# A change to a kernel

A Trainium2 kernel in Tile. Each change is traced through the code before it is run; then its result is given, and at the end why.

## The inputs

From the reference program:

~~~python
D_MODEL = 2048
BATCH = 1
SEQ = 256
DEPTH = 1
SSM_HEAD_DIM = 64
SSM_HEADS = D_MODEL // SSM_HEAD_DIM
D_SSM = SSM_HEADS * SSM_HEAD_DIM
SSM_GROUPS = 8
HEADS_PER_GROUP = SSM_HEADS // SSM_GROUPS
D_STATE = 128
CONV_WIDTH = 4
SSD_CHUNK = 128
D_XBC = D_SSM + 2 * SSM_GROUPS * D_STATE
ATT_HEAD_DIM = 128
ATT_HEADS = D_MODEL // ATT_HEAD_DIM
D_ATT = ATT_HEADS * ATT_HEAD_DIM
DILATION_PAIRS = ((128, 1), (512, 4), (2048, 16))
ATT_BLOCK = 128
D_MIX = D_SSM + D_ATT
IN_SPLITS = (D_SSM,
             D_SSM + D_XBC,
             D_SSM + D_XBC + SSM_HEADS,
             D_SSM + D_XBC + SSM_HEADS + D_ATT,
             D_SSM + D_XBC + SSM_HEADS + 2 * D_ATT)
D_IN_PROJ = D_SSM + D_XBC + SSM_HEADS + 3 * D_ATT
D_FF = 4 * D_MODEL
EPS = 1e-6
kernel_name = "hymba_ssd_dilated_swa_sqrelu"
_drawn_inputs = setup_inputs
def setup_inputs(seed: int = 0) -> dict:
    key = jax.random.key(seed)
    ks = jax.random.split(key, 16)
    L = DEPTH
    def gain(k, n):
        return 1.0 + 0.1 * jax.random.normal(k, (L, n), jnp.float32)
    dt0 = jnp.exp(jax.random.uniform(ks[5], (L, SSM_HEADS), jnp.float32,
                                     math.log(1e-3), math.log(1e-1)))
    dt_bias = dt0 + jnp.log(-jnp.expm1(-dt0))
    return {
        "x": jax.random.normal(ks[0], (BATCH, SEQ, D_MODEL), jnp.float32),
        "norm_mix_pre": gain(ks[1], D_MODEL),
        "w_in": jax.random.normal(ks[2], (L, D_MODEL, D_IN_PROJ), jnp.float32) * D_MODEL ** -0.5,
        "conv_w": jax.random.normal(ks[3], (L, CONV_WIDTH, D_XBC), jnp.float32) * CONV_WIDTH ** -0.5,
        "conv_b": 0.01 * jax.random.normal(ks[4], (L, D_XBC), jnp.float32),
        "dt_bias": dt_bias,
        "a_log": jnp.log(jax.random.uniform(ks[6], (L, SSM_HEADS), jnp.float32, 1.0, 16.0)),
        "d_skip": gain(ks[7], SSM_HEADS),
        "ssm_norm_w": gain(ks[8], D_SSM),
        "w_out": jax.random.normal(ks[9], (L, D_MIX, D_MODEL), jnp.float32) * D_MIX ** -0.5,
        "norm_mix_post": gain(ks[10], D_MODEL),
        "norm_mlp_pre": gain(ks[11], D_MODEL),
        "w_up": jax.random.normal(ks[12], (L, D_MODEL, D_FF), jnp.float32) * D_MODEL ** -0.5,
        "w_down": jax.random.normal(ks[13], (L, D_FF, D_MODEL), jnp.float32) * D_FF ** -0.5,
        "norm_mlp_post": gain(ks[14], D_MODEL),
    }
def setup_inputs(seed=0):
    import zlib
    import numpy as np
    out = dict(_drawn_inputs(seed))
    spreads = {}
    factors = {'conv_b': 5.587}
    for name, (base, spread) in spreads.items():
        noise = np.random.default_rng([zlib.crc32(name.encode()), seed]).standard_normal(out[name].shape)
        drawn = base * np.exp(spread * noise) if base else spread * noise
        out[name] = __import__('jax').numpy.asarray(drawn.astype(out[name].dtype))
    for name, factor in factors.items():
        out[name] = (out[name] * factor).astype(out[name].dtype)
    return out
~~~

## The kernel

This version passes the check below. Parts that the changes do not touch are left out, as marked.

~~~python
from collections import deque
from contextlib import ExitStack
import numpy as np
import concourse.bass as bass
import concourse.tile as tile
from concourse import mybir
from concourse._compat import with_exitstack
F32 = mybir.dt.float32
F32R = mybir.dt.float32r
BF16 = mybir.dt.bfloat16
AF = mybir.ActivationFunctionType
ALU = mybir.AluOpType
P = 128
S = 256
D = 2048
NT = S // P
NK = D // P
DSSM = 2048
NG = 8
HPG = 4
HD = 64
NST = 128
NH = 16
DH = 128
DFF = 8192
EPS = 1e-6
COL_Z = 0
COL_X = DSSM
COL_B = COL_X + DSSM
COL_C = COL_B + NG * NST
COL_DT = COL_C + NG * NST
COL_Q = COL_DT + 32
COL_K = COL_Q + NH * DH
COL_V = COL_K + NH * DH
NB = 512
KB = 2
MASKED = -1.0e30
PAIRS = ((128, 1), (512, 4), (2048, 16))
AHEAD = 1_000_000
BUFS = 5
EARLY = 5
LATE = 3
WARM = 6
STAY = 4
EIGHT = 8
FINE = 4
# ... lines 47 to 53 left out
    def ln_count(q, k):
        d = q[:, None] - k[None, :]
        n = sum(((d >= 0) & (d <= w) & (d % r == 0)).astype(np.int64) for w, r in PAIRS)
        return np.where(n > 0, np.log(np.maximum(n, 1)), MASKED)
# ... lines 58 to 61 left out
def hymba_layer(ctx: ExitStack, tc: tile.TileContext, x, norm_mix_pre, w_in, conv_w, conv_b, dt_bias, a_log,
# ... lines 63 to 65 left out
    w_in, w_out, w_up, w_down = w_in[0], w_out[0], w_up[0], w_down[0]
    xt = x[0].rearrange("(t p) d -> p t d", p=P)
    ot = out[0].rearrange("(t p) d -> p t d", p=P)
    cp = ctx.enter_context(tc.tile_pool(name="cp", bufs=1))
    edge = ctx.enter_context(tc.tile_pool(name="edge", bufs=1, side="right"))
    edge.tile([P, 120], F32, name="edge_r")
    wp = ctx.enter_context(tc.tile_pool(name="wp", bufs=1))
    pacc = ctx.enter_context(tc.tile_pool(name="pacc", bufs=6, space=bass.MemoryType.PSUM))
    psm = ctx.enter_context(tc.tile_pool(name="psm", bufs=2, space=bass.MemoryType.PSUM))
    dram = ctx.enter_context(tc.tile_pool(name="dram", bufs=1, space=bass.MemoryType.DRAM))
    qp = ctx.enter_context(tc.tile_pool(name="qp", bufs=NK // 4))
    ma = ctx.enter_context(tc.tile_pool(name="ma", bufs=4))
    us = []
    def quad(shape, dtype=F32R):
        return qp.tile(shape, dtype, name="q", tag="q")
    def oct_(pool, shape, dtype=F32R):
        return pool.tile(shape, dtype, name="m", tag="m")
    def new_u():
        us[:] = [quad([P, 4, 2, S]) for _ in range(NK // 4)]
    def u(k):
        return us[k // 4][:, k % 4]
    new_u()
    mix = [tuple(oct_(ma, [P, EIGHT, S]) for _ in range(2)) for _ in range(2)]
    def part(k):
        return *mix[k // EIGHT], k % EIGHT
    cst = cp.tile([P, consts.shape[1]], F32, name="cst")
# ... lines 92 to 96 left out
    ones = cp.tile([P, P], F32, name="ones")
    half = cp.tile([P, 16], F32, name="half")
    cp.tile([P, 80], F32, name="edge_l")
    def bank():
        return pacc.tile([P, NB], F32, name="acc")
    def psmall():
        return psm.tile([P, NB], F32, name="ps")
    def rsqrt_mean(dst, sums, n):
        m = cp.tile(list(sums.shape), F32, name="rm", bufs=2)
        nc.vector.tensor_scalar(m, sums, 1.0 / n, EPS, op0=ALU.mult, op1=ALU.add)
        nc.gpsimd.tensor_tensor(dst, m, half[:, :sums.shape[1]], op=ALU.pow)
    def split(hi, lo, src, scale=None):
        if scale is None:
            return (nc.scalar.activation(hi, src, AF.Copy),
                    nc.vector.tensor_tensor(lo, src, hi.bitcast(F32), op=ALU.subtract))
        return (nc.scalar.activation(hi, src, AF.Copy, scale=scale),
                nc.vector.scalar_tensor_tensor(lo, src, scale, hi.bitcast(F32), op0=ALU.mult, op1=ALU.subtract))
    def fetch(src, k0, c0, step=KB, into=None):
        raw = wp.tile([P, KB, NB], F32, name="raw", bufs=4) if into is None else into
        for j in range(0, KB, step):
            rs = slice((k0 + j) * P, (k0 + j + step) * P)
            nc.sync.dma_start(raw[:, j:j + step], src[rs, c0:c0 + NB].rearrange("(k p) n -> p k n", p=P))
        return raw
    def parts():
        return [wp.tile([P, KB, NB], F32R, name=n, bufs=BUFS) for n in ("hi", "lo")]
    behind = []
    def weights(src, k0, c0, fetch=fetch):
        with tc.high_priority(offset=AHEAD):
            raw = fetch(src, k0, c0)
            hi, lo = parts()
            with ExitStack() as order:
                while behind:
                    order.enter_context(tc.issue_after(behind.pop().ins))
                split(hi, lo, raw)
        return hi, lo
    waiting = deque()
    def pump(n=1):
        for _ in range(n):
            if waiting:
                work = waiting.popleft()
                if next(work, work) is not work:
                    waiting.append(work)
    def drain():
        while waiting:
            pump()
    def row_tiles(src, c0, ks, acc, acts, first=True, last=True, lag=0, at_end=None, pumps=1, fetch=fetch):
        held = {}
        n = len(ks)
        for i in range(n + lag):
# ... lines 146 to 160 left out
            pump(pumps)
    def gemm_tokens(src, c0, acts, nk, lag=0, at_end=None, pumps=1):
        acc = [bank() for _ in range(NT)]
        row_tiles(src, c0, range(nk // KB), acc, acts, True, True, lag, at_end, pumps)
        return acc
    def features():
        return [bank().rearrange("p (b s) -> p b s", b=2) for _ in range(4)]
    def products(acc, hi, lo, k0, order):
        for f, j in order:
            nc.tensor.matmul(acc[f], hi[:, j, f * P:(f + 1) * P], u(k0 + j), start=k0 + j == 0, stop=False,
                             skip_group_check=True)
        for f, j in order:
            nc.tensor.matmul(acc[f][:, 0], lo[:, j, f * P:(f + 1) * P], u(k0 + j)[:, 0], start=False,
                             stop=k0 + j == NK - 1, skip_group_check=True)
    def gemm_features(src, c0):
        acc = features()
        for k0 in range(0, NK, KB):
            hi, lo = weights(src, k0, c0)
            edges = k0 in (0, NK - KB)
            for fs in [(f,) for f in range(4)] if edges else [range(4)]:
                products(acc, hi, lo, k0, [(f, j) for f in fs for j in range(KB)])
            pump()
        return acc
    def added(dst, acc):
        with tc.high_priority(offset=AHEAD):
            for f, a in enumerate(acc):
                nc.scalar.activation(dst[:, f], a[:, 1], AF.Copy)
                nc.vector.tensor_tensor(dst[:, f], a[:, 0], dst[:, f], op=ALU.add)
    def act_u(k):
        t = us[k // 4]
        return t[:, :, 0], t[:, :, 1], k % 4
    sq1 = cp.tile([P, NT, 4], F32, name="sq1")
    rstd = cp.tile([P, NT], F32, name="rstd")
    par = cp.tile([P, P], F32, name="par")
    cw = cp.tile([P, 4, 32], F32, name="cw")
    bias_b = cp.tile([P, 32], F32, name="bias_b")
    a_b = cp.tile([P, 32], F32, name="a_b")
    skip_b = cp.tile([P, 32], F32, name="skip_b")
# ... lines 199 to 202 left out
    xp = xp_.enter_context(tc.tile_pool(name="xp", bufs=1, side="right", reuse_waits="tile"))
    xs0 = xp.tile([P, NT, D], F32, name="xs0")
    pre = xp.tile([16, P], F32, name="pre")
    rows = xp.tile([64, P], F32, name="rows")
    crow = xp.tile([P, P], F32, name="crow")
    def warm(n):
        p = psmall()
        for _ in range(n):
            nc.tensor.matmul(p[:, 0:P], ones, ones, start=True, stop=True)
    def load_x(k0):
        cs = slice(k0 * P, (k0 + KB) * P)
        nc.sync.dma_start(xs0[:, :, cs], xt[:, :, cs])
    def load_parameters():
        for r, src in enumerate((norm_mlp_pre, ssm_norm_w)):
            nc.sync.dma_start(rows[16 * r:16 * r + 16], src[0].rearrange("(k p) -> k p", p=P))
        nc.sync.dma_start(rows[32:64], conv_b[0].rearrange("(k p) -> k p", p=P))
        nc.sync.dma_start(crow, conv_w[0].rearrange("w (k p) -> (w k) p", p=P))
        nc.sync.dma_start(cst[:, P:], consts[:, P:])
        for dst, src in ((bias_b, dt_bias), (a_b, a_log), (skip_b, d_skip)):
            nc.sync.dma_start(dst, src[0].partition_broadcast(P))
    def turn_parameters():
        q = psmall()
        nc.tensor.transpose(q[:, 0:64], rows, ident[0:64, 0:64])
        nc.tensor.transpose(q[:, P:2 * P], crow, ident)
        nc.vector.tensor_copy(par[:, 16:80], q[:, 0:64])
        nc.vector.tensor_copy(cw.rearrange("p a b -> p (a b)"), q[:, P:2 * P])
    spare = [bank() for _ in range(2)]
    def turn_x(k0):
        q = [psmall() for _ in range(KB)] if k0 % (2 * KB) else spare
        for f in range(KB):
            for t in range(NT):
                ks = slice((k0 + f) * P, (k0 + f + 1) * P)
                nc.tensor.transpose(q[f][:, t * P:(t + 1) * P], xs0[:, t, ks], ident)
        return q
    def split_x(k0, q, f):
        return split(u(k0 + f)[:, 0], u(k0 + f)[:, 1], q[f][:, :S], w_pre[:, k0 + f:k0 + f + 1])
    def squares(i):
        c, t = divmod(i, NT)
        junk = xp.tile([P, NB], BF16, name="junk", bufs=2)
        nc.scalar.activation(junk, xs0[:, t, c * NB:(c + 1) * NB], AF.Square, accum_out=sq1[:, t, c:c + 1])
    def first_block():
        acc = features()
        raws = {}
        def load(k0):
            raws[k0] = fetch(w_in, k0, COL_B, step=1 if k0 < FINE else KB)
        def part(k0, hi, lo, js):
            split(hi[:, js], lo[:, js], raws[k0][:, js])
# ... lines 250 to 286 left out
    with tc.high_priority(offset=2 * AHEAD), tc.manual_schedule():
# ... lines 288 to 295 left out
    sq = cp.tile([P, NT], F32, name="sq")
    nc.vector.tensor_reduce(sq, sq1, axis=mybir.AxisListType.X, op=ALU.add)
    rsqrt_mean(rstd, sq, D)
    def over_partitions(dst, col):
        p = psmall()
        for t in range(NT):
            dg = cp.tile([P, P], F32, name="dg", bufs=2)
            nc.vector.tensor_scalar(dg, ident, col[:, t:t + 1], None, op0=ALU.mult)
            nc.tensor.matmul(p[:, t * P:(t + 1) * P], ones, dg, start=True, stop=True)
        nc.vector.tensor_copy(dst, p[:, :S])
    rbc = cp.tile([P, S], F32, name="rbc")
    over_partitions(rbc, rstd)
    rbq = cp.tile([P, S], F32, name="rbq")
    nc.vector.tensor_scalar(rbq, rbc, DH ** -0.5, None, op0=ALU.mult)
    mid = ExitStack()
    mp = mid.enter_context(tc.tile_pool(name="mp", bufs=1))
    ssd = ExitStack()
    sp1 = ssd.enter_context(tc.tile_pool(name="sp1", bufs=1, side="right", reuse_waits="tile"))
    dt = cp.tile([P, NT, 32], F32, name="dt")
    dA = cp.tile([P, NT, 32], F32, name="dA")
    acs = cp.tile([P, NT, 32], F32, name="acs")
    eacs = cp.tile([P, 32], F32, name="eacs")
    toend = cp.tile([P, 32], F32, name="toend")
    acs_d = dram.tile([32, S], F32, name="acs_d")
    def steps():
        raw = sp1.tile([P, NK, 32], F32, name="raw_dt")
        nc.scalar.dma_start(raw, w_in[:, COL_DT:COL_DT + 32].rearrange("(k p) n -> p k n", p=P))
        wdt = sp1.tile([P, NK, 64], F32R, name="wdt")
        split(wdt[:, :, 0:32], wdt[:, :, 32:64], raw)
        yield
        yield
        acc = psmall()
        for k in range(NK):
            nc.tensor.matmul(acc[:64, :S], wdt[:, k], u(k)[:, 0], start=k == 0, stop=False)
            nc.tensor.matmul(acc[:64, :S], wdt[:, k], u(k)[:, 1], start=False, stop=k == NK - 1)
        both = sp1.tile([64, S], F32, name="both")
        nc.vector.tensor_copy(both, acc[:64, :S])
        yield
        p = psmall()
        for t in range(NT):
            nc.tensor.matmul(p[:, t * 32:(t + 1) * 32], both[:, t * P:(t + 1) * P], two[:64], start=True, stop=True)
        y = sp1.tile([P, NT, 32], F32, name="dt_y")
        for t in range(NT):
            nc.vector.scalar_tensor_tensor(y[:, t], p[:, t * 32:(t + 1) * 32], rstd[:, t:t + 1], bias_b,
                                           op0=ALU.mult, op1=ALU.add)
        e = sp1.tile([P, NT, 32], F32, name="dt_e")
        nc.vector.scalar_tensor_tensor(e, y, -1.0, y, op0=ALU.mult, op1=ALU.min)
        nc.scalar.activation(e, e, AF.Exp)
        r = sp1.tile([P, NT, 32], F32, name="dt_r")
        nc.vector.tensor_scalar(r, e, 2.0, None, op0=ALU.add)
        nc.vector.reciprocal(r, r)
        s = sp1.tile([P, NT, 32], F32, name="dt_s")
        nc.vector.tensor_mul(s, e, r)
        q = sp1.tile([P, NT, 32], F32, name="dt_q")
        nc.vector.tensor_mul(q, s, s)
        h = sp1.tile([P, NT, 32], F32, name="dt_h")
# ... lines 352 to 356 left out
        ea = sp1.tile([P, 32], F32, name="dt_a")
# ... lines 358 to 364 left out
        for t in range(NT):
            nc.tensor.matmul(p[:, t * 32:(t + 1) * 32], triu, dA[:, t], start=True, stop=True)
        nc.tensor.matmul(p[:, 64:96], ones, dA[:, 0], start=True, stop=True)
        nc.vector.tensor_copy(acs.rearrange("p t h -> p (t h)"), p[:, 0:64])
        nc.scalar.activation(eacs, acs[:, 1], AF.Exp)
# ... lines 370 to 372 left out
        for t in range(NT):
            nc.tensor.matmul(p[:32, t * P:(t + 1) * P], dA[:, t], triu, start=True, stop=True)
        rowed = sp1.tile([32, S], F32, name="rowed")
        nc.vector.tensor_copy(rowed, p[:32, :S])
        nc.scalar.dma_start(acs_d, rowed)
    def conv_block(c0, ft0, acc=None):
        acc = acc or gemm_features(w_in, c0)
        dst = mp.tile([P, 4, S], F32, name="cT", bufs=5)
        for b in range(2):
            added(dst[:, 2 * b:2 * b + 2], acc[2 * b:2 * b + 2])
        for b in range(2):
            pad = sp1.tile([P, 2, S + 3], F32, name="pad", bufs=2)
            nc.gpsimd.memset(pad[:, :, 0:3], 0.0)
            nc.vector.tensor_tensor(pad[:, :, 3:], dst[:, 2 * b:2 * b + 2], rbc[:, None, :].to_broadcast([P, 2, S]),
                                    op=ALU.mult)
            for f in range(2):
                ft = ft0 + 2 * b + f
                d = dst[:, 2 * b + f]
                nc.vector.tensor_scalar(d, pad[:, f, 3:], cw[:, 3, ft:ft + 1], None, op0=ALU.mult)
                for w in (2, 1, 0):
                    nc.vector.scalar_tensor_tensor(d, pad[:, f, w:w + S], cw[:, w, ft:ft + 1], d,
                                                   op0=ALU.mult, op1=ALU.add)
                nc.scalar.activation(d, d, AF.Silu, bias=cb[:, ft:ft + 1])
        return dst
    def gate_block(c0):
        acc = gemm_tokens(w_in, c0, act_u, NK)
        dst = mp.tile([P, NT, NB], F32, name="tk", bufs=3)
        for t in range(NT):
            nc.scalar.activation(dst[:, t], acc[t], AF.Silu, scale=rstd[:, t:t + 1])
        return dst
    def ssd_group(sp, g, bT, cT, xT, z):
        hs = slice(HPG * g, HPG * (g + 1))
        bc = sp.tile([P, HPG, S], F32, name="bc")
        nc.scalar.dma_start(bc, acs_d[hs].partition_broadcast(P))
        p = psmall()
        for c in range(NT):
            cs = slice(c * P, (c + 1) * P)
            nc.tensor.matmul(p[:, cs], bT[:, cs], cT[:, cs], start=True, stop=True)
        nc.tensor.transpose(p[:, S:S + P], bT[:, 0:P], ident)
        cbm = sp.tile([P, NT, P], F32, name="cbm")
        nc.vector.tensor_tensor(cbm, p[:, :S].rearrange("p (c i) -> p c i", c=NT),
                                triu[:, None, :].to_broadcast([P, NT, P]), op=ALU.mult)
        bn = sp.tile([P, P], F32, name="bn")
        nc.vector.tensor_copy(bn, p[:, S:S + P])
# ... lines 417 to 420 left out
        xs = sp.tile([P, NT, HPG, HD], F32, name="xs")
        nc.scalar.activation(xs.rearrange("p c r d -> p c (r d)"), p, AF.Copy)
        xdt = sp.tile([P, NT, HPG, HD], F32, name="xdt")
        for c in range(NT):
            nc.vector.tensor_tensor(xdt[:, c], xs[:, c], dt[:, c, hs, None].to_broadcast([P, HPG, HD]), op=ALU.mult)
        xdd = sp.tile([P, HPG, HD], F32, name="xdd")
        nc.gpsimd.tensor_tensor(xdd, xdt[:, 0], toend[:, hs, None].to_broadcast([P, HPG, HD]), op=ALU.mult)
        for c in range(NT):
            nc.gpsimd.tensor_tensor(xs[:, c], xs[:, c], skip_b[:, hs, None].to_broadcast([P, HPG, HD]), op=ALU.mult)
        yield
        for c in range(NT):
            m = bc[:, :, c * P:(c + 1) * P]
            for r in range(HPG):
                h = HPG * g + r
                nc.vector.tensor_scalar(m[:, r], m[:, r], acs[:, c, h:h + 1], 0.0, op0=ALU.subtract, op1=ALU.min)
            nc.scalar.activation(m, m, AF.Exp)
            nc.vector.tensor_tensor(m, m, cbm[:, c, None, :].to_broadcast([P, HPG, P]), op=ALU.mult)
        p = psmall()
        nc.tensor.matmul(p[:, :S], bn, xdd.rearrange("p r d -> p (r d)"), start=True, stop=True)
        st = sp.tile([P, HPG * HD], F32, name="st")
        nc.vector.tensor_copy(st, p[:, :S])
        yield
        nc.tensor.matmul(p[:, S:], cT[:, P:], st, start=True, stop=True)
        yo = sp.tile([P, HPG, HD], F32, name="yo")
        nc.vector.tensor_tensor(yo, p[:, S:].rearrange("p (r d) -> p r d", r=HPG),
                                eacs[:, hs, None].to_broadcast([P, HPG, HD]), op=ALU.mult)
        nc.gpsimd.tensor_tensor(xs[:, 1], xs[:, 1], yo, op=ALU.add)
        p = psmall().rearrange("p (c r d) -> p c r d", c=NT, r=HPG)
        for c in range(NT):
            for r in range(HPG):
                nc.tensor.matmul(p[:, c, r], bc[:, r, c * P:(c + 1) * P], xdt[:, c, r], start=True, stop=True)
        yg = sp.tile([P, NT, HPG * HD], F32, name="yg")
        nc.vector.tensor_tensor(yg, p.rearrange("p c r d -> p c (r d)"), xs.rearrange("p c r d -> p c (r d)"),
                                op=ALU.add)
        nc.vector.tensor_tensor(yg, yg, z, op=ALU.mult)
        gs = sp.tile([P, NT], F32, name="gs")
        for c in range(NT):
            junk = sp.tile([P, HPG * HD], BF16, name="gj")
            nc.scalar.activation(junk, yg[:, c], AF.Square, accum_out=gs[:, c:c + 1])
        gr = sp.tile([P, NT], F32, name="gr")
# ... lines 461 to 474 left out
    sp = ssd.enter_context(tc.tile_pool(name="sp", bufs=2, side="right", reuse_waits="tile"))
    for hb in range(2):
        bT = conv_block(COL_B + hb * NB, 16 + 4 * hb, first if hb == 0 else None)
        if hb == 0:
            waiting.append(steps())
# ... lines 480 to 487 left out
    def attention(ap, h, qT, kT, v):
        s = psmall()
        nc.tensor.matmul(s[:, 0:P], qT[:, 0:P], kT[:, 0:P], start=True, stop=True)
        nc.tensor.matmul(s[:, P:3 * P], qT[:, P:], kT, start=True, stop=True)
        sm = ap.tile([P, 3 * P], F32, name="sm", bufs=3)
        mx = ap.tile([P, 2], F32, name="mx", bufs=3)
        den = ap.tile([P, 2], F32, name="den", bufs=3)
        spans = ((slice(0, P), m0), (slice(P, 3 * P), m1))
        for t, (cs, mk) in enumerate(spans):
            nc.vector.tensor_tensor_reduce(sm[:, cs], s[:, cs], mk, op0=ALU.add, op1=ALU.min, scale=-1.0,
                                           scalar=3.0e38, accum_out=mx[:, t:t + 1])
            nc.scalar.activation(sm[:, cs], sm[:, cs], AF.Exp, bias=mx[:, t:t + 1], scale=-1.0,
                                 accum_out=den[:, t:t + 1])
        nc.vector.reciprocal(den, den)
        for t, (cs, mk) in enumerate(spans):
            nc.vector.tensor_scalar(sm[:, cs], sm[:, cs], den[:, t:t + 1], None, op0=ALU.mult)
        yield
        p = psmall()
# ... lines 506 to 508 left out
        pT = ap.tile([P, 3 * P], F32, name="pT", bufs=3)
        nc.scalar.activation(pT, p[:, :3 * P], AF.Copy)
        yield
        o = psmall()
        nc.tensor.matmul(o[:, :S], v[:, 0], pT[:, :S], start=True, stop=False)
        nc.tensor.matmul(o[:, P:S], v[:, 1], pT[:, S:], start=False, stop=True)
        h_, l_, i = part(NH + h)
        split(h_[:, i], l_[:, i], o[:, :S])
    def queries(c0, scale):
        acc = gemm_features(w_in, c0)
        dst = mp.tile([P, 4, S], F32, name="cT", bufs=5)
        for b in range(2):
            d = dst[:, 2 * b:2 * b + 2]
            added(d, acc[2 * b:2 * b + 2])
            nc.vector.tensor_tensor(d, d, scale[:, None, :].to_broadcast([P, 2, S]), op=ALU.mult)
        return dst
    for hb in range(4):
        qT = queries(COL_Q + hb * NB, rbq)
        kT = queries(COL_K + hb * NB, rbc)
        if hb == 0:
            drain()
            ssd.close()
            mb = ctx.enter_context(tc.tile_pool(name="mb", bufs=4, side="right", reuse_waits="tile"))
            mix.extend(tuple(oct_(mb, [P, EIGHT, S]) for _ in range(2)) for _ in range(2))
            ap_ = ExitStack()
            ap = ap_.enter_context(tc.tile_pool(name="ap", bufs=2, side="right", reuse_waits="tile"))
        acc = gemm_tokens(w_in, COL_V + hb * NB, act_u, NK)
        v = mp.tile([P, NT, NB], F32, name="tk", bufs=3)
# ... lines 537 to 540 left out
    ssq = cp.tile([P, NT, 4], F32, name="ssq")
    ssh = cp.tile([P, NT, 4], F32, name="ssh")
    rm = cp.tile([P, NT], F32, name="rmix")
    rmlp = cp.tile([P, NT], F32, name="rmlp")
    rff = cp.tile([P, NT], F32, name="rff")
    def columns(n):
        return slice(n * NB, (n + 1) * NB)
    acc = [bank() for _ in range(2 * NT)]
    for k in range(EARLY):
        for b in range(2):
            row_tiles(w_out, b * NB, [k], acc[b::2], part, k == 0, False, pumps=2 if k < 2 else 1)
    assert not waiting
    ap_.close()
    mid.close()
    pp = ctx.enter_context(tc.tile_pool(name="pp", bufs=1, reuse_waits="tile"))
    turns = {"raw": 0, "hl": 0}
    def raw_tile():
        turns["raw"] += 1
        if turns["raw"] % 3:
            return wp.tile([P, KB, NB], F32, name="raw", bufs=4)
        return pp.tile([P, KB, NB], F32, name="raw_p", bufs=2)
    def hl_tiles():
        turns["hl"] += 1
        if turns["hl"] % (BUFS + 1):
            return parts()
        return [pp.tile([P, KB, NB], F32R, name=n) for n in ("hi_p", "lo_p")]
    def strip(dtype=F32):
        return pp.tile([P, NB], dtype, name="uu", tag="uu", bufs=2)
    def quarters(t):
        return t.rearrange("p (i s) -> p i s", s=P)
    class Mix:
        def __init__(self, k):
            self.k = k
        def ready(self):
            pass
        def block(self, j, t):
            h_, l_, r = part(self.k * KB + j)
            return tuple(v[:, r, t * P:(t + 1) * P] for v in (h_, l_))
        def whole(self):
            h_, l_, r = part(self.k * KB)
            return tuple(v[:, r:r + KB].bitcast(F32).rearrange("p j (t s) -> p j t s", t=NT) for v in (h_, l_))
        kept = {}
        room = []
        def two(self):
            return quad([P, 2, 2, 4, P])
        def tile(self):
            if not self.room:
                two = self.two()
                self.room.extend(two[:, i] for i in (1, 0))
            return self.room.pop()
        def source(self):
            a = strip()
            h_, l_ = self.whole()
            nc.vector.tensor_tensor(a.rearrange("p (j t s) -> p j t s", j=KB, t=NT), h_, l_, op=ALU.add)
            return quarters(a)
        def sums(self):
            if self.k not in self.kept:
                a, c = self.source(), quarters(strip())
                nc.vector.tensor_tensor(c[:, 0:2], a[:, 0::3], a[:, 1:2].to_broadcast([P, 2, P]), op=ALU.subtract)
                nc.vector.tensor_tensor(c[:, 2], a[:, 0], c[:, 1], op=ALU.add)
                nc.vector.tensor_tensor(c[:, 3], a[:, 2], c[:, 2], op=ALU.subtract)
                d = self.tile()
                split(d[:, 0], d[:, 1], c)
                self.kept[self.k] = d
            self.d = self.kept[self.k]
        def summed(self, i):
            return self.d[:, 0, i], self.d[:, 1, i]
    class Pre(Mix):
        kept = {}
        room = []
        def block(self, j, t):
            v = u(self.k * KB + j)
            return tuple(v[:, i, t * P:(t + 1) * P] for i in range(2))
        def whole(self):
            r = self.k * KB % 4
            v = us[self.k * KB // 4][:, r:r + KB].bitcast(F32)
            return tuple(v[:, :, i].rearrange("p j (t s) -> p j t s", t=NT) for i in range(2))
        def two(self):
            return oct_(ma, [P, 2, 2, 4, P])
    hid = []
    class Hidden(Mix):
        def raw(self):
            r = self.k * KB % EIGHT
            return hid[self.k * KB // EIGHT][:, r:r + KB]
        split_ = {}
        def ready(self):
            if self.k % 2 == 0 or self.k - 1 not in self.split_:
                v = quad([P, 2, 4, S])
                r = self.k // 2 * 4 % EIGHT
                split(v[:, 0], v[:, 1], hid[self.k // 2 * 4 // EIGHT][:, r:r + 4])
                self.split_[self.k // 2 * 2] = v
            self.v = self.split_[self.k // 2 * 2]
            if self.k % 2:
                del self.split_[self.k - 1]
        def block(self, j, t):
            return tuple(self.v[:, i, self.k % 2 * KB + j, t * P:(t + 1) * P] for i in range(2))
        def source(self):
            return self.raw().rearrange("p j (t s) -> p (j t) s", t=NT)
        room = []
        def sums(self):
            self.kept = {}
            super().sums()
    def aside():
        return [pp.tile([P, 3, NB], F32R, name=n) for n in ("xh", "xl")]
    class Group:
        def __init__(self, src, n, acts, by_seven):
            self.src, self.n, self.acts, self.by_seven = src, n, acts, by_seven
        def fetch(self):
            self.raw = [raw_tile() for _ in range(KB)]
            self.hl = [None, None]
            cs = slice(self.n * NB, (self.n + 2) * NB)
            for j in (1, 0) if self.by_seven else (0, 1):
                k = self.acts.k * KB + j
                nc.sync.dma_start(self.raw[j].rearrange("p b n -> p (b n)"), self.src[k * P:(k + 1) * P, cs])
        def add(self):
            if not self.by_seven:
                return
            self.x = pp.tile([P, 3, NB], F32, name="xr")
            (a0, b0), (a1, b1) = ((r[:, 0], r[:, 1]) for r in self.raw)
            e0, s, t4 = (self.x[:, i] for i in range(3))
            for dst, p, q in ((e0, a0, b0), (s, b0, b1), (b0, e0, b1), (t4, b0, a1)):
                nc.vector.tensor_tensor(dst, p, q, op=ALU.add)
        def part(self, j, tiles):
            self.hl[j] = tiles
            split(*tiles, self.raw[j])
        def divide(self):
            self.acts.ready()
            for j in (1, 0) if self.by_seven else (0, 1):
                if self.hl[j] is None:
                    self.part(j, hl_tiles())
            if self.by_seven:
                self.xhl = aside()
                split(*self.xhl, self.x)
        def plain(self, acc, first=False, last=False, ts=(0, 1), bs=(0, 1)):
            for j in range(KB):
                hi, lo = self.hl[j]
                for t in ts:
                    a_h, a_l = self.acts.block(j, t)
                    for b in bs:
                        a = acc[b + 2 * t]
                        nc.tensor.matmul(a, a_h, hi[:, b], start=first and j == 0, stop=False)
                        nc.tensor.matmul(a, a_h, lo[:, b], start=False, stop=False)
                        nc.tensor.matmul(a, a_l, hi[:, b], start=False, stop=last and j == KB - 1)
        def seven(self, acc, more, first, last):
            block, summed = self.acts.block, self.acts.summed
            (a0, e1), (a1, b1) = ([[v[:, b] for v in hl] for b in range(2)] for hl in self.hl)
            e0, s, t4 = ([v[:, i] for v in self.xhl] for i in range(3))
            for dst, (a_h, a_l), (hi, lo), own in (
                    (acc[0], block(1, 0), a1, False), (acc[1], summed(3), b1, False),
                    (more[0], block(0, 0), a0, True), (more[2], summed(2), e1, True),
                    (more[1], summed(1), e0, True), (more[3], summed(0), s, True), (acc[2], block(1, 1), t4, False)):
                nc.tensor.matmul(dst, a_h, hi, start=own and first, stop=False)
                nc.tensor.matmul(dst, a_h, lo, start=False, stop=False)
                nc.tensor.matmul(dst, a_l, hi, start=False, stop=own and last)
    groups = []
    def plan(src, n, kind, order):
        first = len(groups)
        groups.extend(Group(src, n, kind(abs(k)), by_seven) for k, by_seven in order)
        return range(first, len(groups))
    def order_of(ks, by_seven):
        return [(k, k in by_seven) for k in ks]
    at = {"fetch": 0, "add": 0, "sums": 0, "divide": 0}
    def advance(to, sums=True):
        with tc.high_priority(offset=AHEAD):
            for what, last in (("fetch", to + 2), ("divide", to), ("add", to + 1), ("sums", to + 1)):
                while at[what] <= min(last, len(groups) - 1):
                    g = groups[at[what]]
                    if what == "divide" and at["add"] == at["divide"]:
                        g.add()
                        at["add"] += 1
                    if what == "sums":
                        if g.by_seven:
                            g.acts.sums()
                    else:
                        getattr(g, what)()
                    at[what] += 1
    def run(unit, acc, more, combine=None, hooks={}, to=None, started=False):
        sevens = [i for i in unit if groups[i].by_seven]
        for i in unit[:to]:
            advance(i + 2)
            if i in sevens:
                groups[i].seven(acc, more, i == sevens[0], i == sevens[-1])
            else:
                groups[i].plain(acc, first=i == unit[0] and not started, last=i == unit[-1])
            if sevens and i == sevens[-1]:
                combine(more)
            if i - unit[0] in hooks:
                hooks[i - unit[0]]()
    def combined(r):
        def combine(more):
            u_ = strip()
            nc.scalar.activation(r[0, 0], more[0], AF.Copy)
            nc.vector.tensor_tensor(u_, r[0, 0], more[2], op=ALU.subtract)
            nc.vector.tensor_tensor(r[1, 0], more[3], u_, op=ALU.add)
            nc.vector.tensor_tensor(r[0, 1], more[1], u_, op=ALU.add)
            nc.vector.tensor_tensor(r[1, 1], more[3], r[0, 1], op=ALU.add)
        return combine
    def final(r, acc, t, b):
        nc.vector.tensor_tensor(r[t, b], acc[b + 2 * t], r[t, b], op=ALU.subtract if b else ALU.add)
    def four():
        return {(t, b): pp.tile([P, NB], F32, name="r", bufs=4) for t in range(NT) for b in range(2)}
    def squared(r, acc, t, b, n):
        nc.scalar.activation(acc[b + 2 * t], r, AF.Square, accum_out=ssq[:, t, n:n + 1])
    def weighted(r, n):
        nc.vector.tensor_mul(r, r, wpost[:, n])
    def some_of(t):
        v = cp.tile([P, 1], F32, name="some", bufs=4)
        nc.vector.tensor_scalar(v, ssq[:, t, 0:1], ssq[:, t, 1:2], D * EPS, op0=ALU.add, op1=ALU.add)
        return v
    def scale_of(dst, t, some):
        v = cp.tile([P, 1], F32, name="mean", bufs=2)
        nc.vector.tensor_scalar(v, ssq[:, t, 2:3], some, None, op0=ALU.add)
        m = cp.tile([P, 1], F32, name="mean", bufs=2)
        nc.vector.tensor_scalar(m, ssq[:, t, 3:4], v, 1.0 / D, op0=ALU.add, op1=ALU.mult)
        nc.gpsimd.tensor_tensor(dst[:, t:t + 1], m, half[:, 0:1], op=ALU.pow)
    def load_wpost(pool, src):
        w = oct_(pool, [P, 4, NB], F32)
        nc.gpsimd.dma_start(w.rearrange("p n c -> p (n c)"), src[0].partition_broadcast(P))
        return w
    wo0 = plan(w_out, 0, Mix, order_of(range(EARLY, 16), (6, 9, 12)))
    wo1 = plan(w_out, 2, Mix, order_of((0, 1, 6, 2, 4, 3, 9, 5, 12, 7, 8, 10, 11, 13, 14, 15), (6, 4, 9, 12, 8)))
    up = [plan(w_up, 2 * n, Pre,
               order_of(range(8), ()) if n == 0 else
               order_of((0, 1, 3, 2, 5, 4, 7, 6), (3, 5, 7)) if n < 7 else
               order_of((0, 1, 3, 2, 5, 4, 6, 7), (3, 5))) for n in range(8)]
    down = [plan(w_down, 2 * n, Hidden, order_of(range(32), range(4, 27, 3) if n == 0 else range(3, 25, 3)))
            for n in range(2)]
    region = tc.manual_schedule()
    region.__enter__()
    more = [psmall(), bank(), psmall(), bank()]
    r0 = four()
    def first_end():
        for t in range(NT):
            for b in range(2):
                final(r0, acc, t, b)
                squared(r0[t, b], acc, t, b, b)
        for t in range(NT):
            some[t] = some_of(t)
    some = {}
    run(wo0, acc, more, combined(r0), {len(wo0) - 1: first_end}, started=True)
    acc, more = more, acc
    r1 = {}
    h = []
    def early_loads():
        nonlocal wpost
        wpost = load_wpost(ma, norm_mix_post)
        t4 = oct_(ma, [P, 4, NB], F32)
        r1.update({(t, b): t4[:, 2 * t + b] for t in range(NT) for b in range(2)})
    def load_h(pool, src):
        for t in range(NT):
            h.append(oct_(pool, [P, D], F32))
            nc.gpsimd.dma_start(h[t], src[:, t])
    def first_weighted():
        for t in range(NT):
            for b in range(2):
                weighted(r0[t, b], b)
    wpost = None
    run(wo1, acc, more, combined(r1),
        {5: early_loads, 8: lambda: load_h(ma, xt), 9: first_weighted}, to=-LATE)
    late = wo1[-LATE:]
    hd = dram.tile([P, NT, D], F32, name="hd")
    new_u()
    def sum_up(t, n):
        r = (r0, r1)[n // 2][t, n % 2]
        nc.vector.scalar_tensor_tensor(h[t][:, columns(n)], r, rm[:, t:t + 1], h[t][:, columns(n)],
                                       op0=ALU.mult, op1=ALU.add)
    def turn(t, n):
        for f in range(4):
            k = 4 * n + f
            nc.tensor.transpose(more[n][:, f * P:(f + 1) * P], h[t][:, k * P:(k + 1) * P], ident)
    def split_turned(t, n):
        v = quarters(strip())
        for f in range(4):
            k = 4 * n + f
            nc.scalar.activation(v[:, f], more[n][:, f * P:(f + 1) * P], AF.Copy, scale=w_mlp[:, k:k + 1])
        hi, lo = (us[n][:, :, i, t * P:(t + 1) * P] for i in range(2))
        nc.vector.tensor_copy(hi, v)
        nc.vector.tensor_tensor(lo, v, hi.bitcast(F32), op=ALU.subtract)
    def square_sums(t):
        for n in range(4):
            nc.scalar.activation(strip(BF16), h[t][:, columns(n)], AF.Square, accum_out=ssh[:, t, n:n + 1])
        v = cp.tile([P, 1], F32, name="some", bufs=4)
        nc.vector.tensor_reduce(v, ssh[:, t], axis=mybir.AxisListType.X, op=ALU.add)
        m = cp.tile([P, 1], F32, name="mean", bufs=2)
        nc.vector.tensor_scalar(m, v, D * EPS, 1.0 / D, op0=ALU.add, op1=ALU.mult)
        nc.gpsimd.tensor_tensor(rmlp[:, t:t + 1], m, half[:, 0:1], op=ALU.pow)
        nc.gpsimd.dma_start(hd[:, t], h[t])
    def last_of(t, b):
        final(r1, acc, t, b)
        squared(r1[t, b], acc, t, b, 2 + b)
        if b == 0:
            weighted(r1[t, b], 2)
            return
        scale_of(rm, t, some[t])
        nc.gpsimd.tensor_mul(r1[t, b], r1[t, b], wpost[:, 3])
    lead = up[0][:LATE]
    x_, y_, z_ = (groups[i] for i in late)
    g0, g1, g2 = (groups[i] for i in lead)
    advance(late[-1])
    with tc.high_priority(offset=AHEAD):
        g0.part(0, [v[:, 0:KB] for v in aside()])
    for b in range(2):
        for g in (x_, y_, z_):
            g.plain(acc, last=g is z_, ts=(0,), bs=(b,))
        last_of(0, b)
    sum_up(0, 0)
    sum_up(0, 1)
    x_.plain(acc, ts=(1,))
    advance(lead[0])
    y_.plain(acc, ts=(1,))
# ... lines 851 to 853 left out
    with tc.high_priority(offset=AHEAD):
        g1.part(0, hl_tiles())
    split_turned(0, 0)
    z_.plain(acc, last=True, ts=(1,))
    advance(lead[1])
    split_turned(0, 1)
    g0.plain(acc, first=True, ts=(0,))
    for b in range(2):
        last_of(1, b)
    turn(0, 2)
    g1.plain(acc, ts=(0,))
# ... lines 865 to 868 left out
    with tc.high_priority(offset=AHEAD):
# ... lines 870 to 873 left out
    split_turned(0, 2)
    g0.plain(acc, first=True, ts=(1,))
    split_turned(1, 1)
    advance(lead[2])
    sum_up(1, 2)
    g1.plain(acc, ts=(1,))
# ... lines 880 to 882 left out
    g2.plain(acc, ts=(0,))
    turn(1, 3)
    split_turned(1, 2)
    g2.plain(acc, ts=(1,))
# ... lines 887 to 890 left out
    def up_end(r, acc, n):
        def end():
            for t in range(NT):
                for b in range(2):
                    if n:
                        final(r, acc, t, b)
                    nc.scalar.activation(r[t, b], r[t, b] if n else acc[b + 2 * t], AF.Relu, scale=rmlp[:, t:t + 1])
                    nc.scalar.activation(r[t, b], r[t, b], AF.Square)
            ending.append((r, acc, n))
        return end
    def turned():
        r, acc, n = ending.popleft()
        hid.append(oct_(mb if n < 4 else ma, [P, EIGHT, S], F32))
        for t in range(NT):
            for b in range(2):
                bk = acc[b + 2 * t]
                for f in range(4):
                    nc.tensor.transpose(bk[:, f * P:(f + 1) * P], r[t, b][:, f * P:(f + 1) * P], ident)
                nc.scalar.activation(hid[n][:, 4 * b:4 * b + 4, t * P:(t + 1) * P],
                                     bk.rearrange("p (f s) -> p f s", f=4), AF.Copy)
    for n in range(8):
        r = four()
        unit = up[n] if n else up[0][LATE:]
        hooks = {len(unit) - 1: up_end(r, acc, n)}
        if n:
            hooks[1] = turned
        else:
            hooks.update({i: Pre(k).sums for i, k in ((0, 3), (1, 5), (2, 7))})
        run(unit, acc, more, combined(r), hooks, started=n == 0)
        acc, more = more, acc
    r0 = four()
    run(down[0], acc, more, combined(r0), {1: turned, 31: first_end})
    acc, more = more, acc
    h.clear()
    r1.clear()
    def late_loads():
        nonlocal wpost
        wpost = load_wpost(mb, norm_mlp_post)
        t4 = oct_(mb, [P, 4, NB], F32)
        r1.update({(t, b): t4[:, 2 * t + b] for t in range(NT) for b in range(2)})
    run(down[1], acc, more, combined(r1),
        {8: late_loads, 18: lambda: load_h(mb, hd), 20: first_weighted}, to=-LATE)
    late = down[1][-LATE:]
    advance(late[-1])
    def finish(t):
        def end(b):
            final(r1, acc, t, b)
            squared(r1[t, b], acc, t, b, 2 + b)
            weighted(r1[t, b], 2 + b)
        return end
    def results(t):
        scale_of(rff, t, some[t])
        for n, cs in enumerate((slice(0, 256), slice(256, 512), *(slice(c, c + NB) for c in (512, 1024, 1536)))):
            q = max(n - 1, 0)
            r = (r0, r1)[q // 2][t, q % 2]
            nc.vector.scalar_tensor_tensor(h[t][:, cs], r[:, cs.start - q * NB:cs.stop - q * NB], rff[:, t:t + 1],
                                           h[t][:, cs], op0=ALU.mult, op1=ALU.add)
            (nc.sync, nc.scalar)[n % 2].dma_start(ot[:, t, cs], h[t][:, cs])
    for t in range(NT):
        for b in range(2):
            for i in late:
                groups[i].plain(acc, last=i == late[-1], ts=(t,), bs=(b,))
            finish(t)(b)
        results(t)
    region.__exit__(None, None, None)
_INS = ['x', 'norm_mix_pre', 'w_in', 'conv_w', 'conv_b', 'dt_bias', 'a_log', 'd_skip', 'ssm_norm_w', 'w_out',
        'norm_mix_post', 'norm_mlp_pre', 'w_up', 'w_down', 'norm_mlp_post']
def kernel(**inputs):
    import concourse.bacc as _bacc
    from concourse.bass_utils import run_bass_kernel_spmd as _run
    nc = _bacc.Bacc("TRN2", target_bir_lowering=False, num_devices=1)
    given = {name: np.ascontiguousarray(inputs[name]) for name in _INS}
    given["consts"] = constants()
    arrays, args = {}, []
    for name, a in given.items():
        arrays[f"in_{name}_dram"] = a
        args.append(nc.dram_tensor(f"in_{name}_dram", a.shape, mybir.dt.from_np(a.dtype), kind="ExternalInput").ap())
    args.append(nc.dram_tensor("out_0_dram", (1, S, D), F32, kind="ExternalOutput").ap())
# ... lines 969 to 973 left out
~~~

## The check

Each version is built for the chip and then run in the instruction-level simulator with its race detector on. The run must end, and the outputs must be finite and agree with the reference within bounds. A version can fail by a data race, a semaphore race, a deadlock, NaN or inf, wrong values, a read of memory that it has not written, or a refusal by the build. The simulator fills memory that was never written with NaN and refuses most reads of bytes that still belong to an earlier tile. Tile gives a tile its slot at its first write; tiles of one tag take their slots in the order in which the code first writes them, while other ready work may be reordered; a deadlock over slots is found when the kernel is built. The race detector takes semaphore waits and drains, with what follows from them, as order. Queue order serves between TensorE's matmuls and transposes, except in the row-tile case below; on another engine it does not order a compute instruction's write after an earlier compute instruction's read, whatever the distance. It also counts as data races, when nothing orders them, two engines on one PSUM bank and 32-partition quadrant, reads included; two matmuls from different row tiles of one tiling mode into one bank and quadrant; and two Pool instructions in which different Q7 cores both read or both write the same 16 partitions, the cores being counted from each operand's start partition. A wait on an engine's compute instruction covers its earlier compute instructions. Most reads of SBUF or PSUM bytes last written under another tensor's name are refused, padding included.

## Change 1, to the kernel above

~~~diff
--- before.py
+++ after.py
@@ -596,7 +596,7 @@
         def sums(self):
             if self.k not in self.kept:
                 a, c = self.source(), quarters(strip())
-                nc.vector.tensor_tensor(c[:, 0:2], a[:, 0::3], a[:, 1:2].to_broadcast([P, 2, P]), op=ALU.subtract)
+                nc.vector.tensor_tensor(c[:, 0:2], a[:, 1::2], a[:, 0:2], op=ALU.subtract)
                 nc.vector.tensor_tensor(c[:, 2], a[:, 0], c[:, 1], op=ALU.add)
                 nc.vector.tensor_tensor(c[:, 3], a[:, 2], c[:, 2], op=ALU.subtract)
                 d = self.tile()
@@ -652,14 +652,16 @@
             for j in (1, 0) if self.by_seven else (0, 1):
                 k = self.acts.k * KB + j
                 nc.sync.dma_start(self.raw[j].rearrange("p b n -> p (b n)"), self.src[k * P:(k + 1) * P, cs])
+            if self.by_seven:
+                nc.gpsimd.dma_start(self.raw[0][:, 1], self.src[k * P + P:(k + 2) * P, (self.n + 1) * NB:cs.stop],
+                                    accum_op=ALU.add)
         def add(self):
             if not self.by_seven:
                 return
             self.x = pp.tile([P, 3, NB], F32, name="xr")
-            (a0, b0), (a1, b1) = ((r[:, 0], r[:, 1]) for r in self.raw)
-            e0, s, t4 = (self.x[:, i] for i in range(3))
-            for dst, p, q in ((e0, a0, b0), (s, b0, b1), (b0, e0, b1), (t4, b0, a1)):
-                nc.vector.tensor_tensor(dst, p, q, op=ALU.add)
+            nc.vector.tensor_tensor(self.x[:, 0], self.raw[0][:, 1], self.raw[0][:, 0], op=ALU.subtract)
+            nc.vector.tensor_tensor(self.x[:, 1:3], self.raw[1], self.x[:, 0:1].to_broadcast([P, KB, NB]),
+                                    op=ALU.subtract)
         def part(self, j, tiles):
             self.hl[j] = tiles
             split(*tiles, self.raw[j])
@@ -668,6 +670,8 @@
             for j in (1, 0) if self.by_seven else (0, 1):
                 if self.hl[j] is None:
                     self.part(j, hl_tiles())
+                if j and self.by_seven:
+                    self.add()
             if self.by_seven:
                 self.xhl = aside()
                 split(*self.xhl, self.x)
@@ -683,12 +687,12 @@
                         nc.tensor.matmul(a, a_l, hi[:, b], start=False, stop=last and j == KB - 1)
         def seven(self, acc, more, first, last):
             block, summed = self.acts.block, self.acts.summed
-            (a0, e1), (a1, b1) = ([[v[:, b] for v in hl] for b in range(2)] for hl in self.hl)
-            e0, s, t4 = ([v[:, i] for v in self.xhl] for i in range(3))
+            (a0, s), (a1, b1) = ([[v[:, b] for v in hl] for b in range(2)] for hl in self.hl)
+            x0, x1, x2 = ([v[:, i] for v in self.xhl] for i in range(3))
             for dst, (a_h, a_l), (hi, lo), own in (
                     (acc[0], block(1, 0), a1, False), (acc[1], summed(3), b1, False),
-                    (more[0], block(0, 0), a0, True), (more[2], summed(2), e1, True),
-                    (more[1], summed(1), e0, True), (more[3], summed(0), s, True), (acc[2], block(1, 1), t4, False)):
+                    (more[0], block(0, 0), a0, True), (more[3], summed(0), s, True),
+                    (more[2], summed(2), x0, True), (more[1], summed(1), x2, True), (acc[2], block(1, 1), x1, False)):
                 nc.tensor.matmul(dst, a_h, hi, start=own and first, stop=False)
                 nc.tensor.matmul(dst, a_h, lo, start=False, stop=False)
                 nc.tensor.matmul(dst, a_l, hi, start=False, stop=own and last)
@@ -699,15 +703,12 @@
         return range(first, len(groups))
     def order_of(ks, by_seven):
         return [(k, k in by_seven) for k in ks]
-    at = {"fetch": 0, "add": 0, "sums": 0, "divide": 0}
+    at = {"fetch": 0, "sums": 0, "divide": 0}
     def advance(to, sums=True):
         with tc.high_priority(offset=AHEAD):
-            for what, last in (("fetch", to + 2), ("divide", to), ("add", to + 1), ("sums", to + 1)):
+            for what, last in (("fetch", to + 2), ("divide", to), ("sums", to + 1)):
                 while at[what] <= min(last, len(groups) - 1):
                     g = groups[at[what]]
-                    if what == "divide" and at["add"] == at["divide"]:
-                        g.add()
-                        at["add"] += 1
                     if what == "sums":
                         if g.by_seven:
                             g.acts.sums()
@@ -730,13 +731,13 @@
         def combine(more):
             u_ = strip()
             nc.scalar.activation(r[0, 0], more[0], AF.Copy)
-            nc.vector.tensor_tensor(u_, r[0, 0], more[2], op=ALU.subtract)
+            nc.vector.tensor_tensor(u_, more[2], r[0, 0], op=ALU.add)
             nc.vector.tensor_tensor(r[1, 0], more[3], u_, op=ALU.add)
             nc.vector.tensor_tensor(r[0, 1], more[1], u_, op=ALU.add)
             nc.vector.tensor_tensor(r[1, 1], more[3], r[0, 1], op=ALU.add)
         return combine
     def final(r, acc, t, b):
-        nc.vector.tensor_tensor(r[t, b], acc[b + 2 * t], r[t, b], op=ALU.subtract if b else ALU.add)
+        nc.vector.tensor_tensor(r[t, b], acc[b + 2 * t], r[t, b], op=ALU.add)
     def four():
         return {(t, b): pp.tile([P, NB], F32, name="r", bufs=4) for t in range(NT) for b in range(2)}
     def squared(r, acc, t, b, n):
@@ -757,13 +758,14 @@
         w = oct_(pool, [P, 4, NB], F32)
         nc.gpsimd.dma_start(w.rearrange("p n c -> p (n c)"), src[0].partition_broadcast(P))
         return w
-    wo0 = plan(w_out, 0, Mix, order_of(range(EARLY, 16), (6, 9, 12)))
+    wo0 = plan(w_out, 0, Mix, order_of((5, 6, 7, 9, 10, 8, 11, 12, 13, 14, 15), (6, 9, 8, 12)))
     wo1 = plan(w_out, 2, Mix, order_of((0, 1, 6, 2, 4, 3, 9, 5, 12, 7, 8, 10, 11, 13, 14, 15), (6, 4, 9, 12, 8)))
     up = [plan(w_up, 2 * n, Pre,
                order_of(range(8), ()) if n == 0 else
-               order_of((0, 1, 3, 2, 5, 4, 7, 6), (3, 5, 7)) if n < 7 else
-               order_of((0, 1, 3, 2, 5, 4, 6, 7), (3, 5))) for n in range(8)]
-    down = [plan(w_down, 2 * n, Hidden, order_of(range(32), range(4, 27, 3) if n == 0 else range(3, 25, 3)))
+               order_of((0, 2, 3, 4, 1, 5, 7, 6), (3, 1, 7)) if n < 7 else
+               order_of((0, 2, 3, 4, 1, 5, 6, 7), (3, 1))) for n in range(8)]
+    down = [plan(w_down, 2 * n, Hidden, order_of(range(32), (4, 7, 9, 12, 15, 17, 20, 23, 25, 28) if n == 0 else
+                     (3, 6, 8, 11, 14, 16, 19, 22, 24, 27)))
             for n in range(2)]
     region = tc.manual_schedule()
     region.__enter__()
@@ -915,7 +917,7 @@
         if n:
             hooks[1] = turned
         else:
-            hooks.update({i: Pre(k).sums for i, k in ((0, 3), (1, 5), (2, 7))})
+            hooks.update({i: Pre(k).sums for i, k in ((0, 3), (1, 1), (3, 7))})
         run(unit, acc, more, combined(r), hooks, started=n == 0)
         acc, more = more, acc
     r0 = four()
~~~

### Trace

Step 1, the diff by hunk.
- `Mix.sums`: `c[:, 0:2]` becomes `a[:, 1::2] - a[:, 0:2]`; strips of tag `uu`.
- `Group.fetch`: for a seven, a gpsimd DMA with `accum_op=ALU.add` into `raw[0][:, 1]`, pools `wp`/`pp`.
- `add`: two DVE instructions into `xr` instead of four, `raw` no longer rewritten.
- `divide`: calls `add` after `part(1)`; `at["add"]` leaves `advance`.
- `seven`: operand names and order of products into `more[3]`, `more[2]`, `more[1]`.
- `combine`, `final`: subtractions become additions.
- Orders of `wo0`, `up`, `down`, and the hooks for `Pre(k).sums`.

Step 2, sums. The quarters are a0=(j0,t0), a1=(j0,t1), a2=(j1,t0), a3=(j1,t1). `1::2` of four picks 1 and 3, `0:2` picks 0 and 1; both shapes are [P,2,128]. So c0=a1-a0, c1=a3-a1, and the untouched lines give c2=a0+a3-a1 and c3=a2-c2. Both inputs are SBUF from partition 0, and c0's sign is the only value that turned.

Step 3, the accumulate DMA. For a seven the loop is `(1, 0)`, so `k` ends as `acts.k*KB`. `self.src[k*P+P:(k+2)*P, (n+1)*NB:cs.stop]` is 128 rows of block j=1 and 512 columns of b=1, that is W11. The destination `raw[0][:, 1]` is [P,512] fp32 holding W01, so it becomes s=W01+W11. The Trainium skill's DMA page ties accumulation to the gpsimd path, which this is, and there is no cast. Each destination element is named once.

Step 4, is it ordered after the sync load? The same page warns that an accumulating DMA beside another write of the bytes loses data unless the earlier semaphore has been awaited. Both instructions write the same tile `raw[0]`, so Tile records a write-after-write dependency across the queues and emits the wait. Readers, `add` and `part(0)`, come later in the text and depend on the accumulating write; the slot's next load depends on all accessors. No gap is left between load, accumulate and read.

Step 5, `add`. x0 = s-W00 = W01+W11-W00. Then `raw[1] - x0` broadcast over KB=2 into `x[:, 1:3]`: x1=W10-x0, x2=W11-x0=W00-W01. Output slices 1:3 and input slice 0 are disjoint, and the read of x0 just written on DVE is a tracked dependency. `part(1)` and `part(0)` split unmodified `raw[1]` and (W00, s), which matches `(a0, s), (a1, b1)`.

Step 6, do the products still give the result? M0=a0W00, more3=(a1-a0)s, more2=c2·x0, more1=c1·x2. u=more2+M0 = a0·s+(a3-a1)(s-W00).
- (0,0): a2W10+a0W00.
- (0,1): u+more1 = a0·s+(a3-a1)W11; adding acc[1]=c3W11 leaves a0W01+a2W11.
- (1,0): u+more3 = a3·s-(a3-a1)W00; adding acc[2]=a3(W10-s+W00) leaves a1W00+a3W10.
- (1,1): more3+r01 = a1W01+a3W11.
All four are right with `final` adding for both b. `u_` takes one PSUM input, `more[2]`, and SBUF `r[0, 0]`, legal for DVE. The `own` flags still start each `more` bank once on the first seven and stop on the last.

Step 7, orders. `wo0` holds 5,6,7,9,10,8,11..15: all eleven. Sevens sit at positions 1,3,5,7. The `up` lists each hold 0 to 7; sevens at 2,4,6, or 2,4 for n=7, and none for n=0. `down` is `range(32)` with ten sevens per half, last 28 and 27; the late groups 29 to 31 are plain, as `groups[i].plain` over `late` needs. `combine` follows 27 while r1 was filled at hook 8.

Step 8, `aside` and `xr` with bufs=1 at spacing 2. Before position i, `advance(i+2)` divides i+2, so xh for s+2 is written while seven s has yet to be issued on PE. ACT waits for PE s; PE s needs hl, xhl and sums of s, all emitted on ACT and DVE earlier (`divide` at s-2, `sums` at s-3). No cycle closes, and `wo1`'s sevens at 2,4,6,8,10 already work this way.

Step 9, `q` slots in `down`, four in all. Split quads needed at any time: the pair of i and the next, two. Sum quads carry pairs (4,7),(9,12),(15,17),(20,23),(25,28), first written at i=1,6,12,17,22. At i=6: sums (4,7),(9,12), splits 6-7 and 8-9: four. At i=17: sums (15,17),(20,23), splits 16-17 and 18-19: four. At i=22: (20,23),(25,28), splits 22-23 and 24-25: four. The second half, (3,6),(8,11),(14,16),(19,22),(24,27): at i=16 again two and two. Ten is even, so `room` carries nothing over. It fits exactly.

Step 10, `q` elsewhere. `Mix.kept`: A(6,9), B(8,12), C(4,-): three quads, as needed before. All their sevens end by `wo1` position 10, before us[1] to us[3] are rewritten. For `up[7]`, us[0] is last read by k=1 at position 4 and us[2] by k=5 at 5; the first `Hidden` quad is written before position 6. It finds free slots.

Step 11, `ma` and hooks. Tiles are (3,1) and (7,-). The second is last read in `up[6]`, free for hid[6] at `up[7]` hook 1; the first by `up[7]` position 4, free for hid[7] at `down[0]` hook 1. Hook keys 0,1,3 and 4 do not collide in a unit of five, and `Pre(7).sums` runs well before `up[1]` position 6. Position 2 for the first seven still follows `turned` at hook 1, which uses the same banks; tile dependencies carry those waits.

Step 12, can the gpsimd queue lock? An accumulate for group i+4 waits for its load, which waits for raw slots of i+1 (six tiles, three groups), divided in the earlier advance. In the first `advance(2)`, groups 1 and 3 are sevens; the load of 4 needs divide 1, which needs accumulate 1, ahead of accumulate 3. `load_h` at `wo1` hook 8 waits for PE position 9 (k=7, plain); that group's hl came at run 7, and the last `wo1` seven, position 10, was fetched at run 6, ahead of `load_h`. In `down[1]`, `load_h` at 18 needs groups up to 15 only. None of these waits points back at gpsimd.

Step 13, the omitted lines of the tail could call `advance`, whose signature is unchanged; nothing printed uses `at["add"]` now. Rounding changes little: s is an fp32 sum, split as before, with somewhat more sevens than before.

Step 14, forecast. The riskiest access is the accumulating DMA into `raw[0][:, 1]`, closed by the write dependency on the same tile and by k ending at block 0; the tightest count is four `q` slots. Algebra and slot counts close, so a pass is expected, with the remaining doubt in the builder's handling of the new DMA and in rounding.

Verdict before the run: it passes the check (chance of passing: 82 in 100).

### Result

The version passed the check. It also gave the right result on a Trainium2 chip.

## Why change 1 passed

A near version deadlocked:

~~~text
DeadlockException: Deadlock detected!
Tile xh_7687 (needed by I-7689, InstActivation from kernel.py::110) is waiting for a slot of tag 'xh' (without tag= or offset=, a tile's tag is its name) of pool 'pp' (bufs=1); all of that tag's slots are held by xh_7644.
Tile raw_7777 (needed by I-7779, InstDMACopy from kernel.py::654) is waiting for a slot of tag 'raw' (without tag= or offset=, a tile's tag is its name) of pool 'wp' (bufs=4); all of that tag's slots are held by raw_7628, raw_7629, raw_7673, raw_7736.
If the tiles on a line above must be live at the same time, raise bufs= for their tag or give some of them another tag.
  line 970, in kernel: with tile.TileContext(nc) as tc:
~~~

From that version to this one:

~~~diff
--- before.py
+++ after.py
@@ -763,7 +763,8 @@
     up = [plan(w_up, 2 * n, Pre,
                order_of(range(8), ()) if n == 0 else
-               order_of((0, 2, 3, 1, 5, 4, 7, 6), (3, 1, 5, 7)) if n < 7 else
-               order_of((0, 1, 3, 2, 5, 4, 6, 7), (3, 5))) for n in range(8)]
-    down = [plan(w_down, 2 * n, Hidden, order_of(range(32), range(4, 29, 3) if n == 0 else range(3, 28, 3)))
+               order_of((0, 2, 3, 4, 1, 5, 7, 6), (3, 1, 7)) if n < 7 else
+               order_of((0, 2, 3, 4, 1, 5, 6, 7), (3, 1))) for n in range(8)]
+    down = [plan(w_down, 2 * n, Hidden, order_of(range(32), (4, 7, 9, 12, 15, 17, 20, 23, 25, 28) if n == 0 else
+                     (3, 6, 8, 11, 14, 16, 19, 22, 24, 27)))
             for n in range(2)]
     region = tc.manual_schedule()
@@ -917,5 +918,5 @@
             hooks[1] = turned
         else:
-            hooks.update({i: Pre(k).sums for i, k in ((0, 3), (1, 1), (2, 5), (3, 7))})
+            hooks.update({i: Pre(k).sums for i, k in ((0, 3), (1, 1), (3, 7))})
         run(unit, acc, more, combined(r), hooks, started=n == 0)
         acc, more = more, acc
~~~

The tightest place is `aside()`: `xh` and `xl` sit in `pp`, bufs=1, and `run` calls `advance(i + 2)` before position i is multiplied. `Group.divide` therefore makes ACT wait until an earlier seven has freed `xh`. This is safe only if that seven needs nothing queued later on ACT.

The near order `(0, 2, 3, 1, 5, 4, 7, 6)` with sevens `(3, 1, 5, 7)` has sevens at positions 2, 3, 4 and 6. Position 1's `advance` asks for position 3's `xh` before hook 1 runs `turned`. Its ACT copies empty the banks that have become `more`, which the seven at position 2 overwrites. ACT waits for that seven, and the seven waits for copies behind on ACT.

The message names the slots and the two waiting instructions, an activation and a DMA, but not the `more` banks. Its tile numbers likely fit positions 2 (`xh_7644`) and 3 (`xh_7687`); `raw_7777` is then likely a consequence, since blocked splits keep raw slots occupied.

The passing order `(0, 2, 3, 4, 1, 5, 7, 6)` with `(3, 1, 7)` has positions 2, 4 and 6. Position 4's `xh` is requested in run 2, after `turned`. The kernel before the change had 2, 4 and 6 too. The rule comes from the code's order and the message's slot wait; the near version has no chip run.

The trace in hindsight. The forecast was right. Step 8 decided it, by testing `xh` at bufs=1 against sevens two positions apart. Step 8 is incomplete: its list of what the seven needs leaves out the `more` banks that `turned` empties on ACT. Step 11 names those banks but does not follow their place on ACT's queue relative to the `xh` split. Steps 9 and 12 recount correctly: four `q` quads at the peaks, and no wait pointing back at gpsimd. The result settles the doubts in steps 13 and 14 about rounding and the accumulating DMA, in the simulator and on the chip. Step 13 rests partly on left-out lines.

To carry over. When reordering which groups use a single-buffered tile that is filled two groups ahead, check that the group still holding it needs nothing queued after the fill on the same engine, including hook code that empties its PSUM banks.
